# A change to a kernel

A Trainium2 kernel in raw Bass. Each change is traced through the code before it is run; then its result is given, and at the end why.

## The inputs

From the reference program:

~~~python
D_MODEL = 1024
BATCH = 1
SEQ = 256
DEPTH = 1
GLA_HEADS = 4
GLA_QK_WIDTH = D_MODEL // 2
GLA_V_WIDTH = D_MODEL
GLA_DK = GLA_QK_WIDTH // GLA_HEADS
GLA_DV = GLA_V_WIDTH // GLA_HEADS
GLA_GATE_RANK = 16
GLA_TAU = 16.0
GLA_CHUNK = 64
GLA_NORM_EPS = 1e-5
RWKV_HEAD_DIM = 64
RWKV_WIDTH = D_MODEL
RWKV_HEADS = RWKV_WIDTH // RWKV_HEAD_DIM
RWKV_DECAY_LORA = 64
RWKV_ICLR_LORA = 64
RWKV_GATE_LORA = 128
RWKV_GN_EPS = 64e-5
N_EXPERTS = 32
TOP_K = 4
EXPERT_FF = D_MODEL
SWIGLU_ALPHA = 1.702
SWIGLU_LIMIT = 7.0
MOE_BLOCK = 256
RMS_EPS = 1e-6
GLA_COLS = 2 * GLA_QK_WIDTH + GLA_V_WIDTH + GLA_GATE_RANK + GLA_V_WIDTH
RWKV_COLS = 3 * RWKV_WIDTH + RWKV_DECAY_LORA + RWKV_ICLR_LORA + RWKV_GATE_LORA
GATE_COLS = 2 * D_MODEL
IN_WIDTH = GLA_COLS + RWKV_COLS + GATE_COLS
kernel_name = 'hybrid_gla_rwkv7_moe_block'
~~~

The reference program's inputs, by name, type and shape:

~~~text
x: float32 [1, 256, 1024]
norm_mix_g: float32 [1, 1024]
w_in: float32 [1, 1024, 8464]
gla_gate_up: float32 [1, 16, 512]
gla_gate_bias: float32 [1, 512]
gla_norm_g: float32 [1, 256]
rwkv_mu: float32 [1, 3328]
rwkv_w0: float32 [1, 1024]
rwkv_w2: float32 [1, 64, 1024]
rwkv_a0: float32 [1, 1024]
rwkv_a2: float32 [1, 64, 1024]
rwkv_g2: float32 [1, 128, 1024]
rwkv_k_k: float32 [1, 1024]
rwkv_k_a: float32 [1, 1024]
rwkv_r_k: float32 [1, 16, 64]
rwkv_ln_w: float32 [1, 1024]
rwkv_ln_b: float32 [1, 1024]
w_branch_a: float32 [1, 1024, 1024]
w_branch_b: float32 [1, 1024, 1024]
w_out: float32 [1, 1024, 1024]
norm_ffn_g: float32 [1, 1024]
router_w: float32 [1, 1024, 32]
router_b: float32 [1, 32]
expert_w1: float32 [1, 32, 1024, 2048]
expert_b1: float32 [1, 32, 2048]
expert_w2: float32 [1, 32, 1024, 1024]
expert_b2: float32 [1, 32, 1024]
norm_final_g: float32 [1024]
~~~

## The kernel

This version passes the check below. Parts that the changes do not touch are left out, as marked.

~~~python
from contextlib import ExitStack
import numpy as np
import concourse.bass as bass
from concourse import mybir
ALU = mybir.AluOpType
# ... lines 6 to 11 stand in the diff
T = 256
NT = T // P
D = 1024
KD = D // P
ITERS = 4
CH = 64
NCH = T // CH
HN = 64
E = 32
# ... lines 21 to 28 left out
C_Q, C_K, C_V, C_LR, C_OG = 0, 512, 1024, 2048, 2064
C_RW = 3088
C_R, C_RK, C_RV, C_LORA = C_RW, C_RW + 1024, C_RW + 2048, C_RW + 3072
C_GA, C_GB = C_RW + 3328, C_RW + 3328 + 1024
RANK = 16
R_MIXG, R_W0, R_A0, R_KK, R_KA, R_RK, R_LNW, R_LNB, R_MU, R_GB, R_NG, R_FFN = 0, 8, 16, 24, 32, 40, 48, 56, 64, 90, 94, 96
NROWS = 104
MU_R, MU_K, MU_V, MU_L = R_MU, R_MU + 8, R_MU + 16, R_MU + 24
# ... lines 37 to 45 stand in the diff
    blocks += [(kind, it) for it in range(ITERS) for kind in ROUND]
    blocks += [(kind, it) for it in range(ITERS) for kind in GATES]
    for m in range(4):
        blocks += [("wa", m), ("wb", m)]
    return blocks + [("wo", m) for m in range(4)]
def between(it):
    last = it == ITERS - 1
# ... lines 53 to 61 left out
def fill_order():
    low, order = set(), []
    def z(name):
        low.add(name)
        order.append(name)
    order.append(("par",))
# ... lines 68 to 75 stand in the diff
    for kind in ROUND:
        for j in range(2):
            z(("z", kind, 0, j))
# ... lines 79 to 85 stand in the diff
            for kind, n, j in plan[point]:
                z(("z", kind, n, j))
        more("prep")
        order.extend((("tr", it, kind) for kind in "ABKV"))
        for kind in "BK":
# ... lines 91 to 100 left out
        order.extend([("gs", it), ("gk", it), ("S", it, 0), ("gS", it, 0)])
        more("s0")
        order.extend([("U", it, 1), ("gS", it, 1)])
        more("u1")
# ... lines 105 to 125 stand in the diff
    for m in range(4):
        for tt in range(NT):
# ... lines 128 to 133 left out
    for name in order:
        lo = name in low
# ... lines 136 to 144 left out
):
    order, bank_of, nth_of, fills = fill_order()
    blocks = weight_blocks()
    block_index = {b: n for n, b in enumerate(blocks)}
    with ExitStack() as ctx:
        def sem(name):
            return ctx.enter_context(nc.semaphore(name))
# ... lines 152 to 157 stand in the diff
        headones = keep("headones", [P, P])
        before = keep("before", [P, P])
        stat = keep("stat", [P, 24])
        ffn_col = keep("ffn_col", [P, KD])
        epsc = keep("epsc", [P, 4])
# ... lines 163 to 174 stand in the diff
        w2a2 = sb("w2a2", [P, D])
        g2 = sb("g2", [P, D])
        gup = sb("gup", [RANK, 512])
# ... lines 178 to 189 left out
        uv = sb("uv", [P, 2, 2, T])
# ... lines 191 to 201 left out
        bp = sb("bp", [P, 2, T])
        bon = sb("bon", [P, 2, T])
# ... lines 204 to 216 left out
        gv = sb("gv", [P, 2, NT, T])
        og = sb("og", [P, 2, 2, T])
# ... lines 219 to 232 left out
        def mb(name, shape, dt=F32):
# ... lines 234 to 269 left out
        filled = [sem(f"bank{b}_filled") for b in range(8)]
# ... lines 271 to 279 stand in the diff
        cum_ready, exps_ready = sem("cum_ready"), sem("exps_ready")
        ksq_ready, bprod_ready, knorm_ready = sem("ksq_ready"), sem("bprod_ready"), sem("knorm_ready")
        prepared = sem("prepared")
        eye_ready, u0_ready = sem("eye_ready"), sem("u0_ready")
        ysq_ready, ystd_ready, yB_ready = sem("ysq_ready"), sem("ystd_ready"), sem("yB_ready")
        softplus_ready = sem("softplus_ready")
        b_ready, gexp_ready, gprep_ready = sem("b_ready"), sem("gexp_ready"), sem("gprep_ready")
        gsq_ready, gstd_ready, yA_ready = sem("gsq_ready"), sem("gstd_ready"), sem("yA_ready")
        merged_ready, x1_ready, h2_ready = sem("merged_ready"), sem("x1_ready"), sem("h2_ready")
        mask_sel, route_ready, gexpo = sem("mask_sel"), sem("route_ready"), sem("gexpo")
        mean_ready, last_sums = sem("mean_ready"), sem("last_sums")
        lmax_ready, gatev_ready = sem("lmax_ready"), sem("gatev_ready")
# ... lines 292 to 305 left out
        def view(name, *shape):
            b = banks[bank_of[name]][:, :]
            if len(shape) == 2:
                return b[:, 0:shape[0] * shape[1]].rearrange("p (a b) -> p a b", a=shape[0])
            if len(shape) == 3:
                return b[:, 0:shape[0] * shape[1] * shape[2]].rearrange("p (a b c) -> p a b c", a=shape[0], b=shape[1])
            return b[:, 0:shape[0]]
        def await_filled(eng, name):
            eng.wait_ge(filled[bank_of[name]], nth_of[name] + 1)
        def await_drained(eng, name):
            eng.wait_ge(drained[bank_of[name]], nth_of[name] + 1)
        def wait_after(eng, semaphore, value):
            if not (isinstance(value, int) and value == 0):
                eng.wait_ge(semaphore, value)
        ring_count, slot_total = [], [0] * WRING
# ... lines 321 to 326 stand in the diff
            return pcol[:, row:row + 1]
        win = w_in[0].rearrange("(k p) n -> p k n", p=P)
        branch = {
            "wa": w_branch_a[0].rearrange("(k p) n -> p k n", p=P),
# ... lines 331 to 333 left out
        ehot_ready, last_scattered, last_added = sem("ehot_ready"), sem("last_scattered"), sem("last_added")
        glu_half, lin_ready, gated_ready = sem("glu_half"), sem("lin_ready"), sem("gated_ready")
        block = ctx.enter_context(nc.Block())
        @block.sync
        def _(sp):
# ... lines 339 to 349 left out
            def load_slab(i, n):
                e = i if isinstance(i, int) else i % E
                if n < KD:
                    if not (isinstance(i, int) and i == 0):
                        sp.wait_ge(w1_used, (i - 1) * KD + (n + 1))
                    sp.dma_start(w1s[:, n, :], w1v[bass.ds(e, 1), :, n, :].rearrange("a p n -> (a p) n")).then_inc(w1_in[n], 16)
                else:
                    k = n - KD
                    if not isinstance(i, int):
                        sp.wait_ge(w2_used, (i - 2) * 4 + (k + 1))
                    sp.dma_start(w2s[:, 2 * k:2 * k + 2, :],
# ... lines 361 to 373 stand in the diff
                    sp.dma_start(dst, branch[kind][:, :, 256 * it:256 * it + 256]).then_inc(ready, 16)
                elif kind == "qk":
                    sp.dma_start(dst[:, :, 0:P], win[:, :, C_Q + P * it:C_Q + P * it + P]).then_inc(ready, 16)
                    sp.dma_start(dst[:, :, P:2 * P], win[:, :, C_K + P * it:C_K + P * it + P]).then_inc(ready, 16)
                else:
                    first = {"lora": C_LORA, "lr": C_LR, "rk": C_RK, "rr": C_R, "rv": C_RV, "gv": C_V, "og": C_OG,
                             "ga": C_GA, "gb": C_GB}[kind] + 256 * it
                    width = RANK if kind == "lr" else 256
                    sp.dma_start(dst[:, :, 0:width], win[:, :, first:first + width]).then_inc(ready, 16)
# ... lines 383 to 418 left out
        def _(pool):
            steps = [0]
            def link(ins):
                steps[0] += 1
                ins.then_inc(pool_step, 1)
                pool.wait_ge(pool_step, steps[0])
# ... lines 425 to 436 left out
            def inverses_start(it):
                if it:
                    await_filled(pool, ("PT", it - 1))
                for k in "TG":
                    pool.tensor_copy(mats[k][:, :, :], ident[:, :].unsqueeze(1).broadcast_to([P, 8, P])).then_inc(eye_ready, 1)
            def gla_end(it):
                await_drained(pool, ("go", it))
                link(pool.tensor_tensor(og[:, it % 2, :, :], og[:, it % 2, :, :], gos.rearrange("p (j a) t -> p j (a t)", a=2), ALU.mult))
                pool.wait_ge(gstd_ready, it + 1)
                link(pool.tensor_tensor(dsh[:, 2:4, :], og[:, it % 2, :, :], dsh[:, 4:5, :].broadcast_to([P, 2, T]), ALU.mult))
                for j in range(2):
                    ins = pool.tensor_scalar(yA[:, 2 * it + j, :], dsh[:, 2 + j, :], col(R_NG + j), None, ALU.mult)
                    if j == 0:
# ... lines 450 to 470 stand in the diff
            pool.wait_ge(x1_ready, 1)
# ... lines 472 to 475 left out
        def _(act):
            steps = [0]
            def link(ins):
                steps[0] += 1
                ins.then_inc(act_step, 1)
# ... lines 481 to 486 stand in the diff
                act.activation(hT[:, 4 * tt:4 * tt + 4, :].rearrange("p a b -> p (a b)"), xs[:, tt, :], ACT.Square,
                               accum_out=stat[:, tt:tt + 1]).then_inc(sumsq_ready, 1)
            act.wait_ge(sumsq_ready, 2)
# ... lines 490 to 501 stand in the diff
                    act.wait_ge(shifted, it)
                if kind == "qk" and j == 0 and it >= 2:
                    act.wait_ge(yA_ready, it - 1)
                name = ("z", kind, it, j)
                await_filled(act, name)
                z = view(name, T)
                if kind == "lora":
                    drains(act.activation(zl[:, j, 1:T + 1], z, ACT.Copy), name)
                elif kind == "lr":
                    drains(act.activation(zlr[:, :], z[0:RANK, :], ACT.Copy), name)
                elif kind in ("rk", "rr", "rv"):
                    at = 2 * ("rk", "rr", "rv").index(kind) + j
                    drains(act.activation(zs[:, at, 1:T + 1], z, ACT.Copy), name)
                elif kind == "qk":
                    drains(act.activation((gq, gk)[j][:, par, :], z, ACT.Copy,
                                          scale=float(P) ** -0.5 if j == 0 else 1.0), name)
                elif kind == "gv":
                    drains(act.activation(gv[:, par, j, :], z, ACT.Copy), name)
                elif kind == "og":
                    drains(act.activation(og[:, par, j, :], z, ACT.Copy), name)
# ... lines 522 to 527 stand in the diff
                    act.wait_ge(prepared, it)
                for key, dst, r0 in (("lw", sgw, R_W0), ("la", aa, R_A0)):
                    await_filled(act, (key, it))
                    link(act.activation(dst[:, 0, :], view((key, it), 2, T)[:, 0, :], ACT.Sigmoid, bias=col(r0 + 2 * it)))
                    drains(act.activation(dst[:, 1, :], view((key, it), 2, T)[:, 1, :], ACT.Sigmoid,
                                          bias=col(r0 + 2 * it + 1)), (key, it))
                await_filled(act, ("lg", it))
                if it >= 2:
                    act.wait_ge(yB_ready, it - 1)
                drains(act.activation(gg[:, par, :, :], view(("lg", it), 2, T), ACT.Copy), ("lg", it))
                await_filled(act, ("gl", it))
# ... lines 539 to 551 stand in the diff
                link(act.activation(dsh[:, 0, :], gx[:, it % 2, :], ACT.Abs))
                link(act.activation(dsh[:, 0, :], dsh[:, 0, :], ACT.Exp, scale=-1.0))
                act.activation(dsh[:, 1, :], dsh[:, 0, :], ACT.Ln, bias=1.0).then_inc(softplus_ready, 1)
            def round_(it):
                plan = between(it)
                def more(point):
# ... lines 558 to 560 left out
                for kind in "ABKV":
                    await_filled(act, ("tr", it, kind))
                    drains(act.activation(tm[kind][:, :, :], view(("tr", it, kind), 4, P), ACT.Copy), ("tr", it, kind))
# ... lines 564 to 572 left out
                for lev in LEVELS[1:]:
                    for g in range(4):
                        name = ("Z", it, lev, g)
                        await_filled(act, name)
                        drains(act.activation(mats["Z"][:, 2 * g:2 * g + 2, :], view(name, 2, P), ACT.Copy), name)
                for key, dst in (("Q", Qs), ("PT", PTs)):
                    await_filled(act, (key, it))
                    drains(act.activation(dst[:, :, :], view((key, it), 4, P), ACT.Copy), (key, it))
                more("pt")
                await_filled(act, ("gk", it))
                drains(act.activation(gkt, view(("gk", it), 2, P), ACT.Copy), ("gk", it))
                for point in ("s0", "u1", "s1"):
                    more(point)
# ... lines 586 to 609 stand in the diff
            for kind in ROUND:
                for j in range(2):
                    take(kind, 0, j)
                if kind == ROUND[0]:
                    act.wait_ge(lora_mixed, 1)
                    act.activation(ul[0:64, 0, :], ul[0:64, 0, :], ACT.Tanh).then_inc(lora_act, 1)
                    act.activation(ul[:, 1, :], ul[:, 1, :], ACT.Sigmoid).then_inc(lora_act, 1)
# ... lines 617 to 623 stand in the diff
                for tt in range(NT):
                    await_drained(act, ("out", m, tt))
                    act.activation(gates[:, KD + 2 * m + tt, :], xs[:, tt, 256 * m:256 * m + 256], ACT.Square,
                                   accum_out=stat[:, 16 + 4 * tt + m:17 + 4 * tt + m]).then_inc(sumsq_ready, 1)
            act.wait_ge(mean_ready, 1)
            act.activation(stat[:, 8:10], stat[:, 6:8], ACT.Sqrt, bias=epsc[:, 0:1], scale=1.0 / D).then_inc(sumsq_ready, 1)
# ... lines 630 to 654 left out
            for tt in range(NT):
                act.wait_ge(last_added, 2 * tt + 2)
                act.activation(h2[:, tt, :], xs[:, tt, :], ACT.Square, accum_out=stat[:, 10 + tt:11 + tt]).then_inc(last_sums, 1)
                act.wait_ge(last_sums, 2 * tt + 1)
                act.activation(stat[:, 12 + tt:13 + tt], stat[:, 10 + tt:11 + tt], ACT.Sqrt, bias=epsc[:, 0:1],
                               scale=1.0 / D).then_inc(last_sums, 1)
        @block.vector
        def _(dve):
            steps = [0]
            def link(ins):
                steps[0] += 1
                ins.then_inc(dve_step, 1)
                dve.wait_ge(dve_step, steps[0])
            def drains(ins, name):
# ... lines 669 to 675 stand in the diff
                link(dve.tensor_tensor(diff[:, k, :], ints[:, 2, :], ints[:, 3, :], ALU.subtract))
                if k == 0:
                    dve.tensor_scalar(ident[:, :], diff[:, 0, :], 0.0, None, ALU.is_equal).then_inc(ident_ready, 1)
# ... lines 679 to 681 left out
            dve.tensor_scalar(xn[:, 1, :], xs[:, 1, :], stat[:, 5:6], None, ALU.mult).then_inc(xn_ready, 1)
# ... lines 683 to 694 stand in the diff
                link(dve.scalar_tensor_tensor(out=ul[:, 0, :], in0=dsh[:, 0, :], scalar=col(MU_L), in1=zl[:, 0, 1:T + 1],
                                              op0=ALU.mult, op1=ALU.add))
                dve.scalar_tensor_tensor(out=ul[:, 1, :], in0=dsh[:, 1, :], scalar=col(MU_L + 1),
                                         in1=zl[:, 1, 1:T + 1], op0=ALU.mult, op1=ALU.add).then_inc(lora_mixed, 1)
            def shift(it):
                par = it % 2
                await_drained(dve, ("z", "rv", it, 1))
                link(dve.tensor_tensor(u[:, :, :], zs[:, 0:4, 0:T], zs[:, 0:4, 1:T + 1], ALU.subtract))
                link(dve.tensor_tensor(uv[:, par, :, :], zs[:, 4:6, 0:T], zs[:, 4:6, 1:T + 1], ALU.subtract))
                for n in range(6):
# ... lines 705 to 707 left out
                    ins = dve.scalar_tensor_tensor(out=dst, in0=dst, scalar=col(mu), in1=zs[:, n, 1:T + 1],
# ... lines 709 to 711 left out
                    else:
                        ins.then_inc(shifted, 1)
# ... lines 714 to 718 left out
            def modify(it):
                await_drained(dve, ("la", it))
                for j in range(2):
# ... lines 722 to 746 stand in the diff
                link(dve.scalar_tensor_tensor(out=AR[:, :, 0, :], in0=kk4, scalar=-1.0, in1=w4[2], op0=ALU.mult, op1=ALU.mult))
                link(dve.tensor_tensor(AR[:, :, 1, :], u[:, 2:4, :].rearrange("p j (a t) -> p (j a) t", t=P), w4[0], ALU.mult))
                link(dve.tensor_tensor(aa[:, :, :], kk0[:, :, :], aa[:, :, :], ALU.mult))
                link(dve.tensor_tensor(ch4["b"][:, :, :], aa[:, :, :].rearrange("p j (a t) -> p (j a) t", t=P), w4[1], ALU.mult))
                link(dve.tensor_tensor(ch4["k"][:, :, :], km[:, :, :].rearrange("p j (a t) -> p (j a) t", t=P), w4[1], ALU.mult))
                ends = Wc[:, :, :].rearrange("p j (c t) -> p (j c) t", t=CH)[:, :, CH - 1:CH].broadcast_to([P, 2 * NCH, CH])
                for n, k in enumerate("bk"):
                    ins = dve.tensor_tensor(ch4[k.upper()][:, :, :].rearrange("p a (c t) -> p (a c) t", t=CH),
                                            ch4[k][:, :, :].rearrange("p a (c t) -> p (a c) t", t=CH), ends, ALU.mult)
                    if n == 0:
                        link(ins)
                    else:
                        ins.then_inc(prepared, 1)
                        dve.wait_ge(prepared, it + 1)
# ... lines 761 to 779 left out
            def state(it, c):
                name = ("S", it, c)
                await_filled(dve, name)
                for n in range(4):
# ... lines 784 to 787 left out
                    if c == 0:
                        ins = dve.tensor_copy(dst, src)
                    else:
                        ins = dve.scalar_tensor_tensor(
# ... lines 792 to 797 left out
            def update(it, c):
# ... lines 799 to 804 left out
                else:
                    name = ("U", it, c)
                    await_filled(dve, name)
                    drains(dve.tensor_tensor(U4[h, :, tt, :], view(name, 2, P)[h], Q4[h, :, tt, :], ALU.add), name)
            def round_(it):
                par = it % 2
# ... lines 811 to 816 stand in the diff
                            await_filled(dve, name)
# ... lines 818 to 822 left out
                for hh in range(2):
                    name = ("LL", it, hh)
                    await_filled(dve, name)
# ... lines 826 to 848 left out
                await_filled(dve, name)
# ... lines 850 to 858 left out
                if it + 1 < ITERS:
                    shift(it + 1)
# ... lines 861 to 866 stand in the diff
                drains(dve.scalar_tensor_tensor(out=ys[:, :, :], in0=view(name, 2, T), scalar=-1.0 / HN, in1=ys[:, :, :],
                                                op0=ALU.mult, op1=ALU.add), name)
# ... lines 869 to 881 stand in the diff
            link(dve.tensor_tensor(below[:, :], before[:, :], headones[:, :], ALU.mult))
            link(dve.tensor_tensor(upto[:, :], below[:, :], ident[:, :], ALU.add))
            link(dve.tensor_copy(upto8[:, :], upto[:, :]))
            for k in range(len(LEVELS)):
                link(dve.tensor_scalar(diff[:, 8, :], diff[:, k + 1, :], 0.0, None, ALU.is_equal))
                link(dve.scalar_tensor_tensor(out=low8[:, k, :], in0=diff[:, k, :], scalar=1.0, in1=diff[:, 8, :],
                                              op0=ALU.is_equal, op1=ALU.mult))
# ... lines 889 to 896 stand in the diff
                round_(it)
            for m in range(KD):
                await_filled(dve, ("ba", m))
                drains(dve.tensor_tensor(gates[:, m, :], gates[:, m, :], view(("ba", m), T), ALU.mult), ("ba", m))
# ... lines 901 to 906 stand in the diff
                    await_filled(dve, name)
                    drains(dve.tensor_tensor(xs[:, tt, 256 * m:256 * m + 256], xs[:, tt, 256 * m:256 * m + 256], view(name, T),
                                             ALU.add), name)
                if m:
                    name = ("h2T", m - 1)
                    await_filled(dve, name)
# ... lines 913 to 915 left out
            dve.tensor_reduce(stat[:, 6:8], stat[:, 16:24].rearrange("p (a m) -> p a m", a=NT), AX_X, ALU.add).then_inc(mean_ready, 1)
            name = ("h2T", 3)
            await_filled(dve, name)
# ... lines 919 to 927 left out
            for tt in range(NT):
                ins = dve.scalar_tensor_tensor(out=lg[:, tt, :], in0=view(name, NT, E)[:, tt, :], scalar=stat[:, 8 + tt:9 + tt],
# ... lines 930 to 1009 left out
            def add(i):
# ... lines 1011 to 1045 left out
        def _(pe):
# ... lines 1047 to 1067 left out
            for c in range(KD // 2):
                await_drained(pe, ("hT", c))
            def weights(kind, it):
# ... lines 1071 to 1089 stand in the diff
                    pe.wait_ge(lora_act, 2)
                for key in ("lw", "la", "lg"):
                    name = (key, it)
                    begin(name)
                    for j in range(2):
                        c0 = P * (2 * it + j)
                        if key == "lg":
                            last = pe.matmul(view(name, 2, T)[:, j, :], g2[:, c0:c0 + P], ul[:, 1, :], start=True, stop=True)
                        else:
                            r = slice(0, 64) if key == "lw" else slice(64, 128)
                            last = pe.matmul(view(name, 2, T)[:, j, :], w2a2[r, c0:c0 + P], ul[r, 0, :], start=True, stop=True)
                    end(last, name)
                name = ("gl", it)
# ... lines 1103 to 1113 stand in the diff
                end(pe.matmul(view(name, 512), headones[:, :], bp[:, :, :], start=True, stop=True), name)
            def round_(it):
                par = it % 2
                plan = between(it)
                def more(point):
# ... lines 1119 to 1227 left out
                more("u1")
                state(1)
                gla_state(it, 2)
# ... lines 1231 to 1242 stand in the diff
                for jt in range(4):
                    j, tt = jt // 2, jt % 2
# ... lines 1245 to 1252 left out
                    for hh in range(2):
                        c = slice(HN * hh, HN * hh + HN)
                        last = pe.matmul(view(name, 4, P)[c, jt, :], Us[:, jt, c], mats["Mrb"][:, 4 * hh + jt, :],
# ... lines 1256 to 1262 stand in the diff
                await_drained(pe, ("y", it))
                end(pe.matmul(view(name, 512), headones[:, :], ys[:, :, :], start=True, stop=True), name)
                more("mean")
                name = ("var", it)
                begin(name)
# ... lines 1268 to 1275 stand in the diff
                pe.wait_ge(gprep_ready, it + 1)
                for tt in range(NT):
                    c = slice(P * tt, P * tt + P)
# ... lines 1279 to 1316 left out
            for kind in ROUND:
                for j in range(2):
                    project(kind, 0, j)
                if kind == RANKS_AFTER:
# ... lines 1321 to 1327 stand in the diff
            pe.wait_ge(yB_ready, ITERS)
            for m in range(KD):
                for key, kind, src in (("ba", "wa", yA), ("bb", "wb", yB)):
# ... lines 1331 to 1399 left out
            def expert(i):
# ... lines 1401 to 1422 left out
                first = isinstance(i, int) and i == 0
# ... lines 1424 to 1434 left out
                for f in range(FF // P):
# ... lines 1436 to 1439 left out
                    q, half, b = f // 4, f // 2 % 2, f % 2
# ... lines 1441 to 1498 left out
def kernel(**inputs):
# ... lines 1500 to 1505 left out
    for name in _INS:
        a = _np.ascontiguousarray(inputs[name])
        arrays[f"in_{name}_dram"] = a
        args.append(nc.dram_tensor(f"in_{name}_dram", a.shape, _mybir.dt.from_np(a.dtype), kind="ExternalInput").ap())
    for i, (shape, dtype) in enumerate(_OUTS):
        dt = _mybir.dt.from_np(_np.dtype(dtype))
        args.append(nc.dram_tensor(f"out_{i}_dram", shape, dt, kind="ExternalOutput").ap())
# ... lines 1513 to 1516 left out
~~~

## The check

Each version is built for the chip and then run in the instruction-level simulator with its race detector on. The run must end, and the outputs must be finite and agree with the reference within bounds. A version can fail by a data race, a semaphore race, a deadlock, NaN or inf, wrong values, a read of memory that it has not written, or a refusal by the build. The simulator fills memory that was never written with NaN and refuses most reads of bytes that still belong to an earlier tile. The race detector takes semaphore waits and drains, with what follows from them, as order. Queue order serves between TensorE's matmuls and transposes, except in the row-tile case below; on another engine it does not order a compute instruction's write after an earlier compute instruction's read, whatever the distance. It also counts as data races, when nothing orders them, two engines on one PSUM bank and 32-partition quadrant, reads included; two matmuls from different row tiles of one tiling mode into one bank and quadrant; and two Pool instructions in which different Q7 cores both read or both write the same 16 partitions, the cores being counted from each operand's start partition. A wait on an engine's compute instruction covers its earlier compute instructions. Most reads of SBUF or PSUM bytes last written under another tensor's name are refused, padding included.

## Change 1, to the kernel above

~~~diff
--- before.py
+++ after.py
@@ -6,6 +6,7 @@
 ACT = mybir.ActivationFunctionType
 F32 = mybir.dt.float32
 I32 = mybir.dt.int32
+F32R = mybir.dt.float32r
 U8 = mybir.dt.uint8
 AX_X = mybir.AxisListType.X
 P = 128
@@ -37,9 +38,10 @@
 WRING = 3
 ROUND = ("rk", "rr", "rv", "qk", "gv", "og")
 GATES = ("ga", "gb")
-RANKS_AFTER, NORMS_AFTER = "rv", "qk"
+RANKS_AFTER, NORMS_AFTER = "rv", "gv"
 POINTS = ("prep", "pt", "s0", "u1", "s1", "u2", "s2", "u3", "y", "mean", "var")
-SHARE = ((3, 1, 1, 1, 1, 1, 1, 1, 1, 1, 0),) + ((4, 1, 1, 1, 1, 1, 1, 1, 1, 0, 0),) * 2 + ((4, 1, 1, 1, 1, 1, 1, 1, 1, 1, 3),)
+SHARE = ((2, 1, 1, 1, 1, 1, 1, 2, 0, 1, 1),) * 3 + ((4, 1, 1, 1, 1, 1, 1, 1, 1, 1, 3),)
+VECTOR_SPLITS = (("rk", 0), ("rv", 0))
 LAST_BANKS = (6, 1)
 def weight_blocks():
     blocks = [("lora", 0), ("lr", 0)]
@@ -68,8 +70,6 @@
     order.extend(("hT", c) for c in range(KD // 2))
     def ranks(it):
         order.extend([("lw", it), ("la", it), ("lg", it), ("gl", it)])
-    def norms(it):
-        order.extend([("kn", it), ("bo", it)])
     for j in range(2):
         z(("z", "lora", 0, j))
     z(("z", "lr", 0, 0))
@@ -79,7 +79,7 @@
         if kind == RANKS_AFTER:
             ranks(0)
         if kind == NORMS_AFTER:
-            norms(0)
+            order.extend([("kn", 0), ("bo", 0)])
     for it in range(ITERS):
         plan = between(it)
         def more(point):
@@ -105,21 +105,23 @@
         order.extend([("S", it, 1), ("gS", it, 2)])
         more("s1")
         order.extend([("U", it, 2), ("go", it)])
+        if it + 1 < ITERS:
+            ranks(it + 1)
         more("u2")
         order.append(("S", it, 2))
         more("s2")
         order.extend([("U", it, 3), ("gn", it)])
         more("u3")
+        if it + 1 < ITERS:
+            order.append(("kn", it + 1))
         order.append(("y", it))
         if it + 1 < ITERS:
-            ranks(it + 1)
+            order.append(("bo", it + 1))
         more("y")
         order.append(("mean", it))
         more("mean")
         order.append(("var", it))
         more("var")
-        if it + 1 < ITERS:
-            norms(it + 1)
     for m in range(KD):
         z(("ba", m))
         z(("bb", m))
@@ -152,6 +154,10 @@
         def keep(name, shape, dt=F32):
             return ctx.enter_context(nc.sbuf_tensor(name, shape, dt))
         banks = [ctx.enter_context(nc.psum_tensor(f"bank{b}", [P, 512], F32)) for b in range(8)]
+        def over_next(name, shape):
+            with nc.sbuf_tensor(name, shape, F32R) as t:
+                return t
+        hT_hi = over_next("hT_hi", [P, KD, T])
         xs = keep("xs", [P, NT, D])
         ident = keep("ident", [P, P])
         ones = keep("ones", [P, P])
@@ -163,12 +169,15 @@
         mix = ExitStack()
         def sb(name, shape, dt=F32):
             return mix.enter_context(nc.sbuf_tensor(name, shape, dt))
+        w_lo = over_next("w_lo", [P, WRING, KD, 256])
         wring = sb("wring", [P, WRING, KD, 256])
+        w_hi = over_next("w_hi", [P, 2, KD, 256])
         gates = sb("gates", [P, 16, T])
         gates_end = nc.sbuf_base
         yA = sb("yA", [P, KD, T])
         yB = sb("yB", [P, KD, T])
         kept_to_end = nc.sbuf_base
+        hT_lo = over_next("hT_lo", [P, KD, T])
         hT = sb("hT", [P, KD, T])
         prow = sb("prow", [P, P])
         pcol = sb("pcol", [P, NROWS])
@@ -271,9 +280,11 @@
         drained = [sem(f"bank{b}_drained") for b in range(8)]
         x_in, rows_in, lora_in, late_in = sem("x_in"), sem("rows_in"), sem("lora_in"), sem("late_in")
         w_in_ready = [sem(f"weights_in{s}") for s in range(WRING)]
+        w_lo_by_vector = sem("w_lo_by_vector")
+        hi_ready, w_hi_ready, w_lo_ready, whole = sem("hi_ready"), sem("w_hi_ready"), sem("w_lo_ready"), sem("whole")
         dve_step, act_step, pool_step = sem("dve_step"), sem("act_step"), sem("pool_step")
         raw_consts, mask_ready, consts_ready = sem("raw_consts"), sem("mask_ready"), sem("consts_ready")
-        ident_ready = sem("ident_ready")
+        ident_ready, bon_ready = sem("ident_ready"), sem("bon_ready")
         sumsq_ready, rstd_ready, xn_ready = sem("sumsq_ready"), sem("rstd_ready"), sem("xn_ready")
         lora_mixed, lora_act = sem("lora_mixed"), sem("lora_act")
         shifted = sem("shifted")
@@ -321,6 +332,23 @@
         for n, (kind, _) in enumerate(blocks):
             slot_total[n % WRING] += 32 if kind == "qk" else 16
             ring_count.append(slot_total[n % WRING])
+        def last_tile(kind, it):
+            if kind in branch:
+                return {"wa": ("ba", 2 * it + 1), "wb": ("bb", 2 * it + 1), "wo": ("out", it, NT - 1)}[kind]
+            return ("z", kind, it, 0 if kind == "lr" else 1)
+        split_blocks = block_index[("ga", 0)]
+        def await_lo(eng, n):
+            if blocks[n] in VECTOR_SPLITS:
+                eng.wait_ge(w_lo_by_vector, VECTOR_SPLITS.index(blocks[n]) + 1)
+            else:
+                eng.wait_ge(w_lo_ready, sum(b not in VECTOR_SPLITS for b in blocks[:n + 1]))
+        def join(eng, half):
+            await_filled(eng, ("z", "og", ITERS - 1, 1))
+            k = slice(KD // 2 * half, KD // 2 * half + KD // 2)
+            eng.tensor_tensor(hT[:, k, :], hT_lo[:, k, :].bitcast(F32), hT_hi[:, k, :].bitcast(F32), ALU.add).then_inc(whole, 1)
+        def w_parts(n):
+            width = RANK if blocks[n][0] == "lr" else 256
+            return w_hi[:, n % 2, :, 0:width], w_lo[:, n % WRING, :, 0:width], wring[:, n % WRING, :, 0:width]
         def wslot(kind, it):
             return wring[:, block_index[(kind, it)] % WRING]
         def col(row):
@@ -361,13 +389,12 @@
                                  w2v[bass.ds(e, 1), :, 2 * k:2 * k + 2, :].rearrange("a p k n -> (a p) k n")).then_inc(w2_in[k], 16)
             first_spread = block_index[("wb", 1)]
             slabs_after = dict(zip(range(first_spread, len(blocks)), ((), (0,), (1,), (2,), (3,), (4,), (5, 6), (7, 8), (9, 10, 11))))
-            def last_tile(kind, it):
-                if kind in branch:
-                    return {"wa": ("ba", 2 * it + 1), "wb": ("bb", 2 * it + 1), "wo": ("out", it, NT - 1)}[kind]
-                return ("z", kind, it, 0 if kind == "lr" else 1)
             for n, (kind, it) in enumerate(blocks):
                 if n >= WRING:
                     await_filled(sp, last_tile(*blocks[n - WRING]))
+                if (kind, it) == ("wa", 0):
+                    sp.wait_ge(whole, 2)
+                    sp.dma_start(xs[:, :, :], x[0].rearrange("(a p) d -> p a d", p=P)).then_inc(x_in, 16)
                 dst = wring[:, n % WRING]
                 ready = w_in_ready[n % WRING]
                 if kind in branch:
@@ -450,21 +477,48 @@
                         link(ins)
                     else:
                         ins.then_inc(yA_ready, 1)
+            def bonus(it):
+                await_drained(pool, ("bo", it))
+                pool.tensor_tensor(bon[:, :, :], bp[:, :, :], uv[:, it % 2, :, :], ALU.mult).then_inc(bon_ready, 1)
             def rwkv_end(it):
                 pool.wait_ge(ystd_ready, it + 1)
+                pool.wait_ge(bon_ready, it + 1)
                 link(pool.tensor_tensor(ys4, ys4, ysd, ALU.mult))
                 for j in range(2):
                     link(pool.tensor_scalar(ys[:, j, :], ys[:, j, :], col(R_LNW + 2 * it + j), col(R_LNB + 2 * it + j),
                                             ALU.mult, ALU.add))
                 link(pool.tensor_tensor(ys[:, :, :], ys[:, :, :], bon[:, :, :], ALU.add))
                 pool.tensor_tensor(yB[:, 2 * it:2 * it + 2, :], ys[:, :, :], gg[:, it % 2, :, :], ALU.mult).then_inc(yB_ready, 1)
+            def split_lo(kind, it):
+                if (kind, it) in VECTOR_SPLITS or (kind, it) not in block_index or block_index[(kind, it)] >= split_blocks:
+                    return
+                n = block_index[(kind, it)]
+                pool.wait_ge(w_hi_ready, n + 1)
+                hi, lo, slot = w_parts(n)
+                pool.tensor_tensor(lo, slot, hi.bitcast(F32), ALU.subtract).then_inc(w_lo_ready, 1)
+            for kind in ("lora", "lr") + ROUND:
+                split_lo(kind, 0)
+            split_lo("rk", 1)
             pool.wait_ge(ident_ready, 1)
             inverses_start(0)
+            bonus(0)
+            split_lo("rr", 1)
             for it in range(ITERS):
+                split_lo("rv", it + 1)
+                split_lo("qk", it + 1)
                 if it + 1 < ITERS:
                     inverses_start(it + 1)
+                split_lo("gv", it + 1)
+                split_lo("og", it + 1)
+                split_lo("rk", it + 2)
                 gla_end(it)
+                split_lo("rr", it + 2)
+                if it + 2 == ITERS:
+                    join(pool, 0)
                 rwkv_end(it)
+                if it + 1 < ITERS:
+                    pool.wait_ge(yB_ready, it + 1)
+                    bonus(it + 1)
             pool.wait_ge(late_in, 4 * 16)
             for k in range(KD):
                 pool.tensor_scalar(rw[:, k, :], rw[:, k, :], ffn_col[:, k:k + 1], None, ALU.mult).then_inc(rw_ready, 1)
@@ -481,6 +535,14 @@
                 act.wait_ge(act_step, steps[0])
             def drains(ins, name):
                 ins.then_inc(drained[bank_of[name]], 1)
+            def split_hi(n):
+                if n >= split_blocks:
+                    return
+                act.wait_ge(w_in_ready[n % WRING], ring_count[n])
+                if n >= 2:
+                    await_filled(act, last_tile(*blocks[n - 2]))
+                hi, _, slot = w_parts(n)
+                act.activation(hi, slot, ACT.Copy).then_inc(w_hi_ready, 1)
             act.wait_ge(x_in, 16)
             act.wait_ge(raw_consts, 11)
             for tt in range(NT):
@@ -490,12 +552,16 @@
             act.activation(stat[:, 2:4], stat[:, 0:2], ACT.Sqrt, bias=epsc[:, 0:1], scale=1.0 / D).then_inc(sumsq_ready, 1)
             act.wait_ge(rstd_ready, 1)
             act.activation(xn[:, 0, :], xs[:, 0, :], ACT.Copy, scale=stat[:, 4:5]).then_inc(xn_ready, 1)
+            split_hi(0)
+            split_hi(1)
             await_drained(act, ("par",))
-            for c in range(1, KD // 2, 2):
+            act.wait_ge(xn_ready, 2)
+            for c in range(KD // 2):
                 name = ("hT", c)
                 await_filled(act, name)
-                link(act.activation(hT[:, 2 * c, :], view(name, 2, T)[:, 0, :], ACT.Copy, scale=col(R_MIXG + 2 * c)))
-                drains(act.activation(hT[:, 2 * c + 1, :], view(name, 2, T)[:, 1, :], ACT.Copy, scale=col(R_MIXG + 2 * c + 1)), name)
+                for k in range(2):
+                    act.activation(hT_hi[:, 2 * c + k, :], view(name, 2, T)[:, k, :], ACT.Copy,
+                                   scale=col(R_MIXG + 2 * c + k)).then_inc(hi_ready, 1)
             def take(kind, it, j):
                 par = it % 2
                 if kind == "rk" and j == 0 and it:
@@ -522,6 +588,8 @@
                 else:
                     at = (0 if kind == "ga" else KD) + 2 * it + j
                     drains(act.activation(gates[:, at, :], z, ACT.Sigmoid), name)
+                if name == last_tile(kind, it):
+                    split_hi(block_index[(kind, it)] + 2)
             def ranks(it):
                 par = it % 2
                 if it:
@@ -539,13 +607,18 @@
                 drains(act.activation(gx[:, par, :], view(("gl", it), T), ACT.Identity, bias=col(R_GB + it)), ("gl", it))
             kk_n = sq[:, :, :].rearrange("p a b -> p (a b)")
             y_std = mats["Z"][:, 0:4, :].rearrange("p a b -> p (a b)")
-            def exps(it):
+            def key_root(it):
                 await_filled(act, ("kn", it))
                 act.activation(kk_n, view(("kn", it), 512), ACT.Sqrt).then_inc(drained[bank_of[("kn", it)]], 1)
+            def decays(it):
                 act.wait_ge(cum_ready, it + 1)
                 act.activation(Wi[:, :, :], cc[:, :, :], ACT.Exp, scale=KAPPA).then_inc(exps_ready, 1)
                 act.activation(Wc[:, :, :], cc[:, :, :], ACT.Exp, scale=-KAPPA).then_inc(exps_ready, 1)
                 act.activation(Wp[:, :, :], cm[:, :, :], ACT.Exp, scale=-KAPPA).then_inc(exps_ready, 1)
+            def bonus_sums(it):
+                await_filled(act, ("bo", it))
+                drains(act.activation(bp[:, :, :], view(("bo", it), 2, T), ACT.Copy), ("bo", it))
+            def softplus(it):
                 await_drained(act, ("gl", it))
                 if it >= 1:
                     act.wait_ge(yA_ready, it)
@@ -586,24 +659,29 @@
                 await_filled(act, ("go", it))
                 act.activation(dsh[:, 2:4, :], view(("go", it), 2, T), ACT.Square).then_inc(gsq_ready, 1)
                 drains(act.activation(gos, view(("go", it), 4, P), ACT.Copy), ("go", it))
+                if it + 1 < ITERS:
+                    ranks(it + 1)
                 more("u2")
                 more("s2")
                 await_filled(act, ("gn", it))
                 drains(act.activation(dsh[:, 4, :], view(("gn", it), T), ACT.Sqrt, bias=epsc[:, 1:2], scale=1.0 / 256), ("gn", it))
                 more("u3")
+                if it + 1 < ITERS:
+                    key_root(it + 1)
                 await_filled(act, ("y", it))
                 if it:
                     act.wait_ge(yB_ready, it)
                 drains(act.activation(ys[:, :, :], view(("y", it), 2, T), ACT.Copy), ("y", it))
                 if it + 1 < ITERS:
-                    ranks(it + 1)
+                    decays(it + 1)
+                    bonus_sums(it + 1)
                 more("y")
                 more("mean")
                 await_filled(act, ("var", it))
                 drains(act.activation(y_std, view(("var", it), 512), ACT.Sqrt, bias=epsc[:, 2:3], scale=1.0 / HN), ("var", it))
                 more("var")
                 if it + 1 < ITERS:
-                    exps(it + 1)
+                    softplus(it + 1)
             for j in range(2):
                 take("lora", 0, j)
             take("lr", 0, 0)
@@ -617,7 +695,10 @@
                 if kind == RANKS_AFTER:
                     ranks(0)
                 if kind == NORMS_AFTER:
-                    exps(0)
+                    key_root(0)
+                    decays(0)
+                    bonus_sums(0)
+                    softplus(0)
             for it in range(ITERS):
                 round_(it)
             for m in range(4):
@@ -669,7 +750,7 @@
                 ins.then_inc(drained[bank_of[name]], 1)
                 dve.wait_ge(drained[bank_of[name]], nth_of[name] + 1)
             dve.wait_ge(raw_consts, 11)
-            diff = gates[:, :, :].rearrange("p a b -> p (a b)").rearrange("p (a t) -> p a t", t=P)
+            diff = yB[:, :, :].rearrange("p a b -> p (a b)").rearrange("p (a t) -> p a t", t=P)
             for k in range(7):
                 link(dve.tensor_scalar(ints[:, 2, :], ints[:, 0, :], k, None, ALU.arith_shift_right))
                 link(dve.tensor_scalar(ints[:, 3, :], ints[:, 1, :], k, None, ALU.arith_shift_right))
@@ -683,12 +764,18 @@
             await_filled(dve, ("par",))
             link(dve.tensor_copy(ffn_col[:, :], view(("par",), NROWS)[:, R_FFN:R_FFN + KD]))
             drains(dve.tensor_copy(pcol[:, :], view(("par",), NROWS)), ("par",))
-            for c in range(0, KD // 2, 2):
+            for c in range(KD // 2):
                 name = ("hT", c)
                 await_filled(dve, name)
-                link(dve.tensor_scalar(hT[:, 2 * c, :], view(name, 2, T)[:, 0, :], col(R_MIXG + 2 * c), None, ALU.mult))
-                drains(dve.tensor_scalar(hT[:, 2 * c + 1, :], view(name, 2, T)[:, 1, :], col(R_MIXG + 2 * c + 1), None,
-                                         ALU.mult), name)
+                for k in range(2):
+                    dve.wait_ge(hi_ready, 2 * c + 2)
+                    ins = dve.scalar_tensor_tensor(out=hT_lo[:, 2 * c + k, :], in0=view(name, 2, T)[:, k, :],
+                                                   scalar=col(R_MIXG + 2 * c + k), in1=hT_hi[:, 2 * c + k, :].bitcast(F32),
+                                                   op0=ALU.mult, op1=ALU.subtract)
+                    if k == 0:
+                        link(ins)
+                    else:
+                        drains(ins, name)
             def shift_lora():
                 await_drained(dve, ("z", "lora", 0, 1))
                 link(dve.tensor_tensor(dsh[:, 0:2, :], zl[:, :, 0:T], zl[:, :, 1:T + 1], ALU.subtract))
@@ -722,25 +809,25 @@
                     link(dve.tensor_scalar(km[:, j, :], aa[:, j, :], -1.0, col(R_KA + 2 * it + j), ALU.add, ALU.mult))
                 link(dve.scalar_tensor_tensor(out=km[:, :, :], in0=km[:, :, :], scalar=1.0, in1=u[:, 0:2, :],
                                               op0=ALU.add, op1=ALU.mult))
+                if it:
+                    dve.wait_ge(bon_ready, it)
                 link(dve.scalar_tensor_tensor(out=bp[:, 0, :], in0=u[:, 2, :], scalar=col(R_RK + 2 * it), in1=km[:, 0, :],
                                               op0=ALU.mult, op1=ALU.mult))
                 dve.scalar_tensor_tensor(out=bp[:, 1, :], in0=u[:, 3, :], scalar=col(R_RK + 2 * it + 1), in1=km[:, 1, :],
                                          op0=ALU.mult, op1=ALU.mult).then_inc(bprod_ready, 1)
                 dve.wait_ge(bprod_ready, it + 1)
-            def second_half(it):
+            def cumulate(it):
                 await_drained(dve, ("la", it))
                 link(dve.tensor_tensor_scan(cc[:, :, :].rearrange("p a b -> p (a b)"), chunkmask[:, :],
                                             sgw[:, :, :].rearrange("p a b -> p (a b)"), 0.0, ALU.mult, ALU.add))
                 dve.tensor_tensor(cm[:, :, :], cc[:, :, :], sgw[:, :, :], ALU.subtract).then_inc(cum_ready, 1)
                 dve.wait_ge(cum_ready, it + 1)
+            def normalise(it):
                 await_drained(dve, ("kn", it))
                 link(dve.tensor_scalar(sq[:, :, :], sq[:, :, :], 1e-12, None, ALU.max))
                 link(dve.reciprocal(sq[:, :, :], sq[:, :, :]))
                 link(dve.tensor_tensor(kk0[:, :, :], kk0[:, :, :], sq[:, :, :], ALU.mult))
-                await_filled(dve, ("bo", it))
-                if it:
-                    dve.wait_ge(yB_ready, it)
-                drains(dve.tensor_tensor(bon[:, :, :], view(("bo", it), 2, T), uv[:, it % 2, :, :], ALU.mult), ("bo", it))
+            def second_half(it):
                 dve.wait_ge(exps_ready, 3 * (it + 1))
                 w4 = [w[:, :, :].rearrange("p j (a t) -> p (j a) t", t=P) for w in (Wc, Wi, Wp)]
                 kk4 = kk0[:, :, :].rearrange("p j (a t) -> p (j a) t", t=P)
@@ -811,6 +898,8 @@
                 below2 = below[:, :].unsqueeze(1).broadcast_to([P, 2, P])
                 upto2 = upto[:, :].unsqueeze(1).broadcast_to([P, 2, P])
                 for kind, strict, incl in (("B", "N", "Mrb"), ("K", "Lak", "Mrk")):
+                    if kind == "K" and it:
+                        dve.wait_ge(yB_ready, it)
                     for hh in range(2):
                         for uu in range(2):
                             name = ("L" + kind, it, hh, uu)
@@ -861,6 +950,10 @@
                 update(it, 3)
                 await_drained(dve, ("gn", it))
                 dve.reciprocal(dsh[:, 4, :], dsh[:, 4, :]).then_inc(gstd_ready, 1)
+                if it + 1 < ITERS:
+                    modify(it + 1)
+                    cumulate(it + 1)
+                    normalise(it + 1)
                 await_drained(dve, ("y", it))
                 name = ("mean", it)
                 await_filled(dve, name)
@@ -869,13 +962,13 @@
                 dve.tensor_tensor(ysd, ys4, ys4, ALU.mult).then_inc(ysq_ready, 1)
                 dve.wait_ge(ysq_ready, it + 1)
                 if it + 1 < ITERS:
-                    modify(it + 1)
+                    second_half(it + 1)
+                if it + 2 == ITERS:
+                    join(dve, 1)
                 await_drained(dve, ("var", it))
                 dve.reciprocal(ysd, ysd).then_inc(ystd_ready, 1)
                 if it + 1 < ITERS:
-                    second_half(it + 1)
                     gla_decay(it + 1)
-            shift_lora()
             dve.wait_ge(ident_ready, 1)
             link(dve.tensor_scalar(before[:, :], diff[:, 0, :], 0.0, None, ALU.is_lt))
             link(dve.tensor_scalar(headones[:, :], diff[:, 6, :], 0.0, None, ALU.is_equal))
@@ -889,8 +982,16 @@
                 link(dve.scalar_tensor_tensor(out=up8[:, k, :], in0=diff[:, k, :], scalar=-1.0, in1=diff[:, 8, :],
                                               op0=ALU.is_equal, op1=ALU.mult))
             dve.sem_inc(consts_ready, 1)
+            shift_lora()
+            for kind, it in VECTOR_SPLITS:
+                n = block_index[(kind, it)]
+                dve.wait_ge(w_hi_ready, n + 1)
+                hi, lo, slot = w_parts(n)
+                dve.tensor_tensor(lo, slot, hi.bitcast(F32), ALU.subtract).then_inc(w_lo_by_vector, 1)
             shift(0)
             modify(0)
+            cumulate(0)
+            normalise(0)
             second_half(0)
             gla_decay(0)
             for it in range(ITERS):
@@ -901,6 +1002,7 @@
                 await_filled(dve, ("bb", m))
                 drains(dve.tensor_tensor(gates[:, KD + m, :], gates[:, KD + m, :], view(("bb", m), T), ALU.mult), ("bb", m))
                 dve.tensor_tensor(gates[:, m, :], gates[:, m, :], gates[:, KD + m, :], ALU.add).then_inc(merged_ready, 1)
+            dve.wait_ge(x_in, 2 * 16)
             for m in range(4):
                 for tt in range(NT):
                     name = ("out", m, tt)
@@ -1071,19 +1173,30 @@
                 n = block_index[(kind, it)]
                 pe.wait_ge(w_in_ready[n % WRING], ring_count[n])
                 return wslot(kind, it)
-            def tile(name, w, j, token_major, more=None):
+            def tile(name, kind, it, j):
                 begin(name)
+                n = block_index[(kind, it)]
+                token_major = kind == "gv"
+                if n < split_blocks:
+                    await_lo(pe, n)
+                    hi, lo, _ = w_parts(n)
+                    parts = [(hi, hT_hi), (hi, hT_lo), (lo, hT_hi)]
+                else:
+                    pe.wait_ge(whole, 2)
+                    parts = [(weights(kind, it), hT[:, :, :])]
+                o = view(name, T)[0:RANK, :] if kind == "lr" else view(name, T)
+                cols = slice(0, RANK) if kind == "lr" else slice(P * j, P * j + P)
                 for k in range(KD):
-                    if token_major:
-                        last = pe.matmul(view(name, T), hT[:, k, P * j:P * j + P], w[:, k, :], start=(k == 0), stop=(k == KD - 1))
-                    elif name[1] == "lr":
-                        last = pe.matmul(view(name, T)[0:RANK, :], w[:, k, 0:RANK], hT[:, k, :], start=(k == 0), stop=(k == KD - 1))
-                    else:
-                        last = pe.matmul(view(name, T), w[:, k, P * j:P * j + P], hT[:, k, :], start=(k == 0), stop=(k == KD - 1))
+                    for m, (w, h) in enumerate(parts):
+                        first, end_ = k == 0 and m == 0, k == KD - 1 and m == len(parts) - 1
+                        if token_major:
+                            last = pe.matmul(o, h[:, k, P * j:P * j + P], w[:, k, :], start=first, stop=end_)
+                        else:
+                            last = pe.matmul(o, w[:, k, cols], h[:, k, :], start=first, stop=end_)
                 end(last, name)
             def project(kind, it, j):
                 name = ("z", kind, it, j)
-                tile(name, weights(kind, it), j, kind == "gv")
+                tile(name, kind, it, j)
             def ranks(it):
                 if it == 0:
                     pe.wait_ge(lora_in, 4 * 16)
@@ -1103,11 +1216,12 @@
                 begin(name)
                 await_drained(pe, ("z", "lr", 0, 0))
                 end(pe.matmul(view(name, T), gup[:, P * it:P * it + P], zlr[:, :], start=True, stop=True), name)
-            def norms(it):
+            def key_norm(it):
                 name = ("kn", it)
                 begin(name)
                 pe.wait_ge(ksq_ready, it + 1)
                 end(pe.matmul(view(name, 512), headones[:, :], sq[:, :, :], start=True, stop=True), name)
+            def bonus(it):
                 name = ("bo", it)
                 begin(name)
                 pe.wait_ge(bprod_ready, it + 1)
@@ -1231,12 +1345,16 @@
                 more("s1")
                 update(2)
                 gla_out(it)
+                if it + 1 < ITERS:
+                    ranks(it + 1)
                 more("u2")
                 state(2)
                 more("s2")
                 update(3)
                 gla_norm(it)
                 more("u3")
+                if it + 1 < ITERS:
+                    key_norm(it + 1)
                 name = ("y", it)
                 begin(name)
                 await_drained(pe, ("U", it, NCH - 1))
@@ -1256,7 +1374,7 @@
                                          start=False, stop=True, skip_group_check=True)
                 end(last, name)
                 if it + 1 < ITERS:
-                    ranks(it + 1)
+                    bonus(it + 1)
                 more("y")
                 name = ("mean", it)
                 begin(name)
@@ -1268,8 +1386,6 @@
                 pe.wait_ge(ysq_ready, it + 1)
                 end(pe.matmul(view(name, 512), headones[:, :], ysd, start=True, stop=True), name)
                 more("var")
-                if it + 1 < ITERS:
-                    norms(it + 1)
             def gla_scores(it):
                 name = ("gs", it)
                 begin(name)
@@ -1321,7 +1437,8 @@
                     ranks(0)
                 if kind == NORMS_AFTER:
                     pe.wait_ge(consts_ready, 1)
-                    norms(0)
+                    key_norm(0)
+                    bonus(0)
             for it in range(ITERS):
                 round_(it)
             pe.wait_ge(yA_ready, ITERS)
~~~

### Trace

1. Hunks in order.
- `F32R` is added. `NORMS_AFTER` becomes "gv". `SHARE` rows 0 to 2 change. `VECTOR_SPLITS` names ("rk",0) and ("rv",0).
- `fill_order`: `ranks(it+1)` follows "go", "kn" precedes "y", "bo" follows it.
- Float32r aliases: `hT_hi` over `xs`, `w_lo` over `wring`, `w_hi` over `gates`, `hT_lo` over `hT`.
- New semaphores: `w_lo_by_vector`, `hi_ready`, `w_hi_ready`, `w_lo_ready`, `whole`, `bon_ready`.
- Helpers `await_lo`, `join`, `w_parts`; `last_tile` is hoisted.
- SP reloads `xs` before ("wa",0), on `x_in`.
- Pool: `bonus`, `split_lo`, `join(pool, 0)`.
- ACT: `split_hi`, all `hT_hi` writes, `exps` split in three, `bonus_sums` new, `ranks` earlier.
- DVE: `diff` moves to `yB`; `hT_lo`; `cumulate`, `normalise`; the `bon` block and its `yB_ready` wait leave; a new `yB_ready` wait; two splits; `join(dve, 1)`; `x_in` at 32.
- PE: three matmuls per k; `norms` split and moved.

2. Alias sizes per partition. `hT_hi` 8·256·4 = 8192 B, `xs` 2·1024·4 = 8192 B. `w_hi` 2·8·256·4 = 16384 B, equal to `gates`. `w_lo` and `hT_lo` match their hosts. `diff` gets 2048/128 = 16 rows of `yB` and uses index 8 at most. No alias spills into a neighbour.

3. Does `hT_hi` overwrite `xs` under a reader? `act.wait_ge(xn_ready, 2)` covers both `xn` producers, and `sumsq_ready` 2 covers the Squares, which also write `hT` as scratch. DVE writes `hT_lo` behind `dve.wait_ge(hi_ready, 2 * c + 2)`: 2, 4, 6, 8. That wait also keeps ACT and DVE off bank ("hT", c) together. PE waits for all four drains before projecting. The allocations of `xn` and `ints` are left out.

4. Names in the weight ring. Blocks: lora 0, lr 1, rk0 2, rr0 3, rv0 4, qk0 5, gv0 6, og0 7, rk1 8, …, og3 25, ga0 26 = `split_blocks`. For each n the DMA writes `wring`, ACT reads `wring` and writes `w_hi[n % 2]`, the split reads `wring` and `w_hi` and writes `w_lo`, and PE reads `w_hi` and `w_lo`. For "lr" all four use columns 0:16. From n = 26 PE reads `wring` after a fresh full-width DMA. Every read finds its own name.

5. Reuse of slots. `split_hi(n)` waits `await_filled(act, last_tile(*blocks[n - 2]))`; PE passed `await_lo` for n−2 before that tile, so the split's read of `w_hi` is covered too. The DMA for n waits for the last tile of n−3, which follows the `w_lo` write the same way. Pool splits in block order (0, 1, 3, 5, 6, 7, 8, …, 25), so the counts hold: n = 3 needs 3, n = 5 needs 4, n = 25 needs 24, and Pool makes 24 increments.

6. Can the prologue lock? `split_hi(2)` follows the take of lora j=1, and DVE splits rk0 at `w_hi_ready` 3 after `shift_lora`. `split_hi(4)` is issued inside the take of rk0 j=1, ahead of `act.wait_ge(lora_mixed, 1)`. Pool's split of 8 needs the take of gv0 j=1, which precedes `key_root(0)`. `bonus(0)` needs `bonus_sums(0)`; og0 was split earlier, and the split of 9 comes afterwards. The chain advances.

7. Rounds. The new row sums to 12 tiles and the last to 16. The body of `between` is left out; in `ROUND` order the tiles fall as prep rk,rk; pt rr; s0 rr; u1 rv; s1 rv; u2 qk; s2 qk; u3 gv,gv; mean og; var og. In round 0 Pool's splits of 10, 11, 12, 13, 14 unlock at prep, s0, s1, s2, u3, each before PE needs that block. `gla_end(0)` follows; `softplus(1)` needs `yA_ready` 1 only at the round's end. The split of 15 unlocks at var, which needs `ysq_ready` and not `rwkv_end(0)`. In round 1 the qk2 take needs `yA_ready` 1 and `ranks(2)` needs `yB_ready` 1, both from round 0. `shift(it+1)` sits just before `update(it, 3)`, after s1. In round 3 ("rv",4) is not in `block_index` and the split returns. No cycle appears.

8. `bp`, `bon`, `uv`. ACT overwrites `bp` after ("bo", it) is filled, that is after PE read it. Pool reads it after the drain. `modify(it)` rewrites `bp` behind `dve.wait_ge(bon_ready, it)`. `bonus(it+1)` rewrites `bon` behind `pool.wait_ge(yB_ready, it + 1)`, and `rwkv_end` reads it behind `bon_ready`. `shift(2)` rewrites `uv[:, 0]` in round 1, after `modify(1)` waited `bon_ready` 1. All four are ordered.

9. Moved preparation. `ranks(it+1)` on ACT writes `sgw` and `aa` behind `prepared`. `decays(it+1)` rewrites `Wc`, `Wi`, `Wp` behind `cum_ready`, raised after `update(it, 3)`, so earlier DVE reads are covered. `cumulate(it+1)` rewrites `cc` and `cm` after `second_half(it)` waited `exps_ready`. `second_half(it+1)` writes `AR` and `ch4` after "mean" is filled, which covers PE's earlier matmuls. `normalise` waits for the "kn" drain, and PE fills "kn" without needing anything later from DVE.

10. The removed block took `await_filled(dve, ("bo", it))` and `dve.wait_ge(yB_ready, it)`. Is something that `rwkv_end` reads now exposed? ACT still waits `yB_ready` before writing `ys` and `gg`. `y_std` lives in `mats["Z"]`, and the new `dve.wait_ge(yB_ready, it)` before kind "K" stands early in the next round. The definitions of `ys4`, `ysd`, `gos` and the first writer of "Z" are left out. The printed ACT write of `gos` comes after `softplus(it)` waited `yA_ready`.

11. `join` and the reload. Both halves wait for ("z","og",3,1), PE's last read of `hT_hi` and `hT_lo`, and write disjoint k ranges, 0:4 and 4:8. That tile follows the "var" matmul, which needs `ysq_ready` 3, raised before DVE's join. `whole` gets exactly two increments and both waiters ask for 2. SP then rewrites all of `xs` under its own name, and DVE reads it behind `x_in` 32. ACT's first `gates` write follows a ga fill, after all `w_hi` readers.

12. Legality and values. Pool's new operands are SBUF and start at partition 0. The DVE `hT_lo` instruction has one PSUM tensor input. Each group of a block below `split_blocks` has `start=first` true once and 24 matmuls into one tile. The Trainium skill, "PSUM — Partial Sum Buffer", names float32r matmuls as running on trn2; on Pool writing float32r, or a 16-column float32r stationary operand, the Trainium skill does not say. The sum hi·hi + hi·lo + lo·hi drops only the second-order lo·lo term.

13. Forecast. No fault follows from the printed lines. The open risks, in the order met, are a build refusal of a float32r operand, an unprinted early user of `gates`, and an alias behind step 10. The riskiest new access is the reload of `xs` over `hT_hi`, closed by `sp.wait_ge(whole, 2)`. The version is expected to pass.

Verdict before the run: it passes the check (chance of passing: 71 in 100).

### Result

The version passed the check.

## Why change 1 passed

A near version read memory that it had not written, or went out of bounds:

~~~text
RuntimeError: Attempt to read data for sbuf tensor hT (id: 22) accessed memory that's potentially conflicting with
  - hT_lo (line 158, 
~~~

From that version to this one:

~~~diff
--- before.py
+++ after.py
@@ -346,5 +346,5 @@
             await_filled(eng, ("z", "og", ITERS - 1, 1))
             k = slice(KD // 2 * half, KD // 2 * half + KD // 2)
-            eng.tensor_tensor(hT[:, k, :], hT[:, k, :], hT_hi[:, k, :].bitcast(F32), ALU.add).then_inc(whole, 1)
+            eng.tensor_tensor(hT[:, k, :], hT_lo[:, k, :].bitcast(F32), hT_hi[:, k, :].bitcast(F32), ALU.add).then_inc(whole, 1)
         def w_parts(n):
             width = RANK if blocks[n][0] == "lr" else 256
~~~

The change lays float32r tensors over existing ones with `over_next`: `hT_hi` over `xs`, `w_lo` over `wring`, `w_hi` over `gates`, `hT_lo` over `hT`. The deciding rule comes from the check's statement and the message: most reads of SBUF or PSUM bytes last written under another tensor's name are refused, and a `tensor_tensor` input like `join`'s is among them.

The easiest place to break it is `join`. The bytes of `hT` are last written by DVE's `scalar_tensor_tensor(out=hT_lo[:, 2 * c + k, :], ...)`, for c in 0 to 3 and k in 0 to 1, so all 8 rows carry the name `hT_lo`. The passing `join` reads them as `hT_lo[:, k, :].bitcast(F32)` and writes `hT[:, k, :]`. The two halves, rows 0:4 and 4:8, return every row to the name `hT`. PE reads `hT` only behind `pe.wait_ge(whole, 2)`.

The near version read `hT[:, k, :]` as the first input. The message names exactly that pair, a read of `hT` conflicting with `hT_lo`. It does not print the engine; likely the first `join` to run. Both forms address the same bytes, so the refusal concerns names; on a chip this is not run.

`xs` follows the same rule: SP rewrites it behind `sp.wait_ge(whole, 2)`, and DVE reads it behind `dve.wait_ge(x_in, 2 * 16)`.

The trace in hindsight. Steps 4 and 11 decided it: step 4 followed names through the weight ring, step 11 ordered `join` and the `xs` reload. Step 11 listed `join`'s waits and ranges but did not state that its read goes through `hT_lo`, the line the near version got wrong. Step 13 ranked the `xs` reload the riskiest new access instead.

Step 7 guessed the tile placement, with `between` left out. Steps 3 and 10 rested on left-out allocations and definitions.

The result settles, for the build and simulator only, the float32r operands of step 12, the unprinted user of `gates`, and step 10's aliases.

To carry over. When a change allocates one tensor over another's bytes, list for every read the name under which those bytes were last written. An in-place merge must read through the alias that wrote them, and write the host name before any reader of the host runs.
